# A change to a kernel

A Trainium2 kernel in Tile. Each change is traced through the code before it is run; then its result is given, and at the end why.

## The inputs

From the reference program:

~~~python
D_MODEL = 2048
BATCH = 1
SEQ = 256
DEPTH = 1
GRID_W = 64
CTX_LEN = 256
N_MOD = 6
SSD_HEAD_DIM = 64
SSD_HEADS = 32
SSD_WIDTH = SSD_HEADS * SSD_HEAD_DIM
SSD_GROUPS = 4
SSD_HPG = SSD_HEADS // SSD_GROUPS
SSD_STATE = 128
SSD_BC = SSD_GROUPS * SSD_STATE
SSD_CHUNK = 128
CONV_W = 4
CONV_PAD_LEFT = 2
LRU_WIDTH = D_MODEL
LRU_HEADS = 16
LRU_HEAD_DIM = LRU_WIDTH // LRU_HEADS
LRU_C = 8.0
FFN_HIDDEN = ((8 * D_MODEL + 2) // 3 + 255) // 256 * 256
IN_SIZES = (SSD_WIDTH, SSD_WIDTH, SSD_BC, SSD_BC, 2 * SSD_HEADS, LRU_WIDTH, LRU_WIDTH)
IN_COLS = sum(IN_SIZES)
IN_SPLITS = tuple(int(s) for s in np.cumsum(IN_SIZES)[:-1])
EPS = 1e-6
kernel_name = "hybrid_ssd_rglru_prefix_dit_block"
_first_inputs = setup_inputs
_narrow_inputs = setup_inputs
~~~

The reference program's inputs, by name, type and shape:

~~~text
x: float32 [1, 256, 2048]
c: float32 [1, 2048]
ctx: float32 [1, 256, 2048]
c_ctx: float32 [2048]
w_ada: float32 [1, 2048, 12288]
b_ada: float32 [1, 12288]
norm_mix: float32 [1, 2048]
norm_ffn: float32 [1, 2048]
w_in: float32 [1, 2048, 9280]
ssd_conv_w: float32 [1, 4, 3072]
ssd_conv_b: float32 [1, 3072]
ssd_dt_bias: float32 [1, 2, 32]
ssd_a_log: float32 [1, 2, 32]
ssd_d: float32 [1, 32]
ssd_norm: float32 [1, 2048]
w_out_ssd: float32 [1, 2048, 2048]
lru_conv_w: float32 [1, 4, 2048]
lru_conv_b: float32 [1, 2048]
lru_w_a: float32 [1, 2, 16, 128, 128]
lru_b_a: float32 [1, 2, 2048]
lru_w_x: float32 [1, 2, 16, 128, 128]
lru_b_x: float32 [1, 2, 2048]
lru_lambda: float32 [1, 2, 2048]
w_out_lru: float32 [1, 2048, 2048]
w_gate: float32 [1, 2048, 4096]
b_gate: float32 [1, 4096]
w_o: float32 [1, 2048, 2048]
ffn_w13: float32 [1, 2048, 11264]
ffn_w2: float32 [1, 5632, 2048]
final_norm: float32 [2048]
~~~

## The kernel

This version passes the check below. Parts that the changes do not touch are left out, as marked.

~~~python
# ... lines 1 to 3 stand in the diff
from concourse import mybir
from concourse._compat import with_exitstack
F32 = mybir.dt.float32
F32R = mybir.dt.float32r
AF = mybir.ActivationFunctionType
ALU = mybir.AluOpType
PSUM = bass.MemoryType.PSUM
P = 128
D = 2048
KT = D // P
T = 256
NH = 32
NG = 4
GRID_W = 64
ROWS = T // GRID_W
FH = 5632
FT = FH // P
# ... lines 21 to 26 stand in the diff
    ("lba", 32), ("lbx", 32), ("lam", 32), ("bgate", 32), ("c", 16), ("cc", 16),
]
COL = {}
_n = 0
for _k, _w in _COLS:
    COL[_k] = _n
# ... lines 33 to 46 stand in the diff
    cp = ctx.enter_context(tc.tile_pool(name="cp", bufs=1))
    wp = ctx.enter_context(tc.tile_pool(name="wp", bufs=4))
    tp = ctx.enter_context(tc.tile_pool(name="tp", bufs=2))
    big = ctx.enter_context(tc.tile_pool(name="big", bufs=1))
    pp = ctx.enter_context(tc.tile_pool(name="pp", bufs=2, space=PSUM))
    V = cp.tile([P, NCOL], F32, name="V")
    nc.sync.dma_start(V, vec)
    K = cp.tile([P, 3 * P + 2], F32, name="K")
    nc.sync.dma_start(K, cst)
    ident, mU, mL, sel = K[:, 0:P], K[:, P:2 * P], K[:, 2 * P:3 * P], K[:, 3 * P:3 * P + 2]
    DV = cp.tile([64, 2], F32, name="DV")
# ... lines 58 to 63 stand in the diff
    def col(name, i=0, n=1):
        o = COL[name] + i
        return V[:, o:o + n]
    T1 = big.tile([P, KT, 2 * T], F32R, name="T1")
    T2 = big.tile([P, KT, 2 * T], F32R, name="T2")
    yD = tc.dram_tile([KT, P, T], F32, name="yD")
# ... lines 70 to 75 stand in the diff
        return ps_tile("mm", name, 3)
    def lru_ps(name):
        return ps_tile("lru", name, 2)
    def ssd_ps(name):
        return ps_tile("ssd", name, 3)
# ... lines 81 to 87 stand in the diff
        dve.tensor_tensor(b, a, a, ALU.mult)
        dve.tensor_scalar(c, b, 1.0 / 17, None, ALU.mult)
        for k in (15, 13, 11, 9, 7, 5, 3):
            dve.scalar_tensor_tensor(c, c, 1.0 / k, b, ALU.add, ALU.mult)
        dve.scalar_tensor_tensor(a, c, 1.0, a, ALU.add, ALU.mult)
        dve.tensor_scalar(b, x, 0.0, None, ALU.max)
        dve.scalar_tensor_tensor(dst, a, 2.0, b, ALU.mult, ALU.add)
    def prep(job):
        job.w = []
        for k0 in range(0, job.kts, KP):
            n = min(KP, job.kts - k0)
            raw = wp.tile([P, KP, P], F32, tag="raw", name="raw", bufs=4)
            nc.sync.dma_start(raw[:, :n, :job.m], job.src[:, k0:k0 + n, :])
            if job.m < P:
                dve.memset(raw[:, :n, job.m:], 0.0)
            h = wp.tile([P, KP, P], F32R, tag="wh", name="wh", bufs=4)
            l = wp.tile([P, KP, P], F32R, tag="wl", name="wl", bufs=4)
# ... lines 105 to 110 stand in the diff
        for k in range(job.kts):
            h, l = job.w[k // KP]
            wh, wl = h[:, k % KP, :], l[:, k % KP, :]
            s, e = k == 0, k == last
            if job.mode == "both":
                pe.matmul(ps, wh, T1[:, k, :], start=s, stop=False)
                pe.matmul(ps, wh, T2[:, k, :], start=False, stop=False)
                pe.matmul(ps, wl, T1[:, k, :], start=False, stop=e)
            elif job.mode == "lat":
                pe.matmul(ps[:, :T], wh, T1[:, k, :T], start=s, stop=False)
                pe.matmul(ps[:, :T], wh, T2[:, k, :T], start=False, stop=False)
                pe.matmul(ps[:, :T], wl, T1[:, k, :T], start=False, stop=e)
            else:
                a = job.act(k)
                pe.matmul(ps, wh, a, start=s, stop=False, skip_group_check=True)
# ... lines 126 to 139 stand in the diff
        dve.tensor_tensor(t, ps[:, :T], t, ALU.add)
        return t
    def split(dst, src):
        act.copy(dst[:, :T], src)
# ... lines 144 to 206 stand in the diff
            act.copy(pad[:, 1, 2:2 + T], ps[:, T:])
        else:
            act.copy(pad[:, :nseq, 2:2 + T], ps[:, :nseq * T].rearrange("p (s t) -> p s t", s=nseq))
# ... lines 210 to 218 stand in the diff
    def gate_job(n):
# ... lines 220 to 281 stand in the diff
        wt = sd["wt"] = dk.tile([P, 7, 64], F32, name="wt")
        dec = sd["dec"] = dk.tile([P, 64], F32, name="dec")
        with tc.tile_pool(name="dp", bufs=1) as dp:
            x, t0, t1, t2, dt = (dp.tile([64, 2 * T], F32, name=f"dt{i}") for i in range(5))
# ... lines 286 to 292 stand in the diff
            on = ones[:64]
            o2 = t0
            dve.memset(o2, 1.0)
            ac = dp.tile([64, T], F32, name="ac")
            ex = dp.tile([64, P + T], F32, name="ex")
            f, b = slice(0, 32), slice(32, 64)
            def scan(o, i, n, pr):
                dve.tensor_tensor_scan(o, o2[pr, :n], i, 0.0, ALU.mult, ALU.add)
# ... lines 301 to 304 left out
            dve.memset(ex, 0.0)
            scan(ex[f, 0:P - 1][:, ::-1], da[f, 1:P][:, ::-1], P - 1, f)
            scan(ex[b, 1:P], da[b, P:2 * P - 1], P - 1, b)
            scan(ex[f, P:P + T - 1][:, ::-1], da[f, T + 1:2 * T][:, ::-1], T - 1, f)
            scan(ex[b, P + 1:P + T], da[b, T:2 * T - 1], T - 1, b)
# ... lines 310 to 316 stand in the diff
            pt = ssd_ps("pt")
            for i, src in enumerate((dt[:, 0:P], dt[:, P:T], ac[:, 0:P], ac[:, P:T],
                                     ex[:, 0:P], ex[:, P:2 * P], ex[:, 2 * P:])):
                pe.transpose(pt[:, 64 * i:64 * i + 64], src, ident[:64, :64])
            act.copy(wt.rearrange("p a b -> p (a b)"), pt[:, :7 * 64])
            dg = dp.tile([64, 64], F32, name="dg")
            dve.tensor_scalar(dg[f], ident[f, :64], ac[f, P - 1:P], None, ALU.mult)
# ... lines 324 to 335 stand in the diff
        def f(ps):
            gp = sd["gp"]
            Cm = sd["C"] = gp.tile([P, T], F32, tag="C", name="Cm", bufs=2)
            conv(ps, Cm.unsqueeze(1), col("cw", 4 * (20 + g), 4), col("cb", 20 + g), 1)
            sd["XS"] = gp.tile([P, 4, 2 * T], F32, tag="XS", name="XS", bufs=2)
        return f
    def xs_evac(g, t):
        def f(ps):
# ... lines 344 to 429 stand in the diff
                    for e in range(2):
# ... lines 431 to 485 stand in the diff
            act.activation(acc, t, AF.Square)
        else:
            act.activation(q, t, AF.Square)
            dve.tensor_tensor(acc, acc, q, ALU.add)
    def total_rstd(acc, name):
# ... lines 491 to 549 stand in the diff
            t = halves(ps, "wo")
# ... lines 551 to 574 stand in the diff
    def ffn_jobs(n):
# ... lines 576 to 606 stand in the diff
        return np.asarray(inputs[n])
    def ktiles(w):
        k, n = w.shape
        return w.reshape(k // P, P, n // P, P).transpose(2, 1, 0, 3)
    def chan(v, *lead):
        v = np.asarray(v)
        return v.reshape(-1, P).T
    w_in = a("w_in")[0]
    z, xs, bc, dt, xr, yr = np.split(w_in, [2048, 4096, 5120, 5184, 7232], axis=1)
    w_ada = a("w_ada")[0]
    sh, sc = w_ada[:, :D], w_ada[:, D:2 * D]
    def ada(w):
# ... lines 619 to 634 left out
    x = a("x")[0].T.reshape(KT, P, T)
    cx = a("ctx")[0].T.reshape(KT, P, T)
    wa, wx = a("lru_w_a")[0], a("lru_w_x")[0]
    return [
        np.concatenate([x, cx], axis=2).transpose(1, 0, 2),
# ... lines 640 to 646 stand in the diff
        ktiles(a("ffn_w13")[0]), ktiles(a("ffn_w2")[0]),
    ]
def kernel(**inputs):
    import numpy as _np
    import concourse.bacc as _bacc
    import concourse.tile as _tile
    from concourse import mybir as _mybir
# ... lines 654 to 656 left out
    for i, a in enumerate(_layout(inputs)):
        a = _np.ascontiguousarray(a)
        arrays[f"in_{i}_dram"] = a
        args.append(nc.dram_tensor(f"in_{i}_dram", a.shape, _mybir.dt.from_np(a.dtype), kind="ExternalInput").ap())
    args.append(nc.dram_tensor("out_0_dram", (P, KT, T), F32, kind="ExternalOutput").ap())
# ... lines 662 to 666 left out
~~~

## The check

Each version is built for the chip and then run in the instruction-level simulator with its race detector on. The run must end, and the outputs must be finite and agree with the reference within bounds. A version can fail by a data race, a semaphore race, a deadlock, NaN or inf, wrong values, a read of memory that it has not written, or a refusal by the build. The simulator fills memory that was never written with NaN and refuses most reads of bytes that still belong to an earlier tile. Tile gives a tile its slot at its first write; tiles of one tag take their slots in the order in which the code first writes them, while other ready work may be reordered; a deadlock over slots is found when the kernel is built.

## Change 1, to the kernel above

~~~diff
--- before.py
+++ after.py
@@ -1,3 +1,4 @@
+from collections import deque
 from contextlib import ExitStack
 import concourse.bass as bass
 import concourse.tile as tile
@@ -21,6 +22,7 @@
 EPS = 1e-6
 LRU_C = 8.0
 KP = 8
+N0 = 7
 _COLS = [
     ("nmix", 16), ("nffn", 16), ("fnorm", 16), ("ssdn", 16), ("bada", 96),
     ("cw", 96), ("cb", 24), ("dsk", 16), ("lcw", 64), ("lcb", 16),
@@ -33,14 +35,15 @@
     _n += _w
 NCOL = _n
 class Job:
-    def __init__(self, src, kts, mode, act, evac, m=P):
+    def __init__(self, src, kts, mode, act, evac, m=P, pre=None):
         self.src, self.kts, self.mode, self.act, self.evac, self.m = src, kts, mode, act, evac, m
+        self.pre = pre
         self.w = None
 @with_exitstack
 def hybrid_block(
     ctx: ExitStack, tc: tile.TileContext,
     xT, crow, vec, dtv, cst, w_ada_m, w_ada_r,
-    w_xr, w_xs, w_bc, w_dt, w_yr, w_z, w_gate, lru_w, w_os, w_ol, w_o, w13, w2, out,
+    w_x0, w_xr, w_xs, w_bc, w_dt, w_yr, w_z, w_gate, lru_w, w_os, w_ol, w_o, w13, w2, out,
 ):
     nc = tc.nc
     act, dve, pe = nc.scalar, nc.vector, nc.tensor
@@ -58,6 +61,7 @@
     nc.sync.dma_start(DV, dtv)
     ones = cp.tile([P, P], F32, name="ones")
     dve.memset(ones, 1.0)
+    junk = cp.tile([P, 1], F32, name="junk")
     epsb = cp.tile([P, 2], F32, name="epsb")
     dve.memset(epsb[:, 0:1], EPS)
     dve.memset(epsb[:, 1:2], 1e-30)
@@ -70,6 +74,13 @@
     rD = tc.dram_tile([KT, P, T], F32, name="rD")
     gD = tc.dram_tile([2 * KT, P, T], F32, name="gD")
     acD = tc.dram_tile([2, 2, NH, P], F32, name="acD")
+    prev = [None]
+    def fn(dst, src, func, **kw):
+        i = act.activation(dst, src, func, **kw).ins
+        if prev[0] is not None:
+            tc.add_manual_dep(i, prev[0].name, mybir.DependencyInfo(
+                mybir.DependencyClass.NoSync, mybir.DependencyReason.DATA), reason="table order")
+        prev[0] = i
     def ps_tile(tag, name, bufs):
         return pp.tile([P, 2 * T], F32, tag=tag, name=name, bufs=bufs)
     def mm_ps(name):
@@ -81,7 +92,7 @@
     def log1p_exp(dst, x, tmp):
         a, b, c = tmp
         dve.scalar_tensor_tensor(a, x, -1.0, x, ALU.mult, ALU.min)
-        act.activation(a, a, AF.Exp)
+        fn(a, a, AF.Exp)
         dve.tensor_scalar(b, a, 2.0, None, ALU.add)
         dve.reciprocal(c, b)
         dve.tensor_tensor(a, a, c, ALU.mult)
@@ -105,6 +116,8 @@
             act.copy(h[:, :n], raw[:, :n])
             dve.tensor_sub(l[:, :n], raw[:, :n], h[:, :n].bitcast(F32))
             job.w.append((h, l))
+        if job.pre:
+            job.pre()
     def product(job):
         ps = mm_ps("ps")
         last = job.kts - 1
@@ -126,14 +139,25 @@
                 pe.matmul(ps[:, T:], wl, a[:, :T], start=False, stop=e, skip_group_check=True)
         job.w = None
         job.evac(ps)
-    def run(jobs, ahead=2):
-        for j in jobs[:ahead]:
-            if j.w is None:
-                prep(j)
+    bg = deque()
+    def run(jobs, ahead=2, after=(), ada=(), every=1):
+        line = list(jobs) + list(after)
+        ada = deque(ada)
         for i, j in enumerate(jobs):
-            if i + ahead < len(jobs) and jobs[i + ahead].w is None:
-                prep(jobs[i + ahead])
+            for a in line[i:i + ahead + 1]:
+                if a.w is None:
+                    prep(a)
             product(j)
+            if i % every == every - 1 and ada:
+                ada_rest(ada.popleft())
+            for _ in range(2 if len(bg) > 7 else 1):
+                if bg:
+                    bg.popleft()()
+        for n in ada:
+            ada_rest(n)
+    def flush():
+        while bg:
+            bg.popleft()()
     def halves(ps, name):
         t = tp.tile([P, T], F32, tag="hv", name=name, bufs=4)
         act.copy(t, ps[:, T:])
@@ -144,63 +168,96 @@
         dve.tensor_sub(dst[:, T:], src, dst[:, :T].bitcast(F32))
     def rstd_of(ps, n, name):
         r = tp.tile([P, n], F32, tag="rstd", name=name, bufs=1)
-        act.activation(r, ps[:, :n], AF.Sqrt, bias=epsb[:, 0:1], scale=1.0 / D)
+        fn(r, ps[:, :n], AF.Sqrt, bias=epsb[:, 0:1], scale=1.0 / D)
         dve.reciprocal(r, r)
         return r
     MA = cp.tile([P, 4, KT], F32, name="MA")
-    SL = cp.tile([P, 32], F32, name="SL")
+    SL = cp.tile([P, 3, 32], F32, name="SL")
     with tc.tile_pool(name="st", bufs=1) as sp:
         X = sp.tile([P, KT, 2 * T], F32, name="X")
         for q in range(4):
             nc.sync.dma_start(X[:, 4 * q:4 * q + 4, :], xT[:, 4 * q:4 * q + 4, :])
         C = sp.tile([P, KT, 32], F32, name="C")
         dve.memset(C, 0.0)
-        act.activation(C[:, :, 0], col("c", 0, KT), AF.Silu)
-        act.activation(C[:, :, 1], col("cc", 0, KT), AF.Silu)
+        fn(C[:, :, 0], col("c", 0, KT), AF.Silu)
+        fn(C[:, :, 1], col("cc", 0, KT), AF.Silu)
         lt = [sp.tile([P, 32], F32, name=f"lt{i}") for i in range(4)]
         dve.tensor_scalar(lt[3], col("lam", 0, 32), -1.0, None, ALU.mult)
-        log1p_exp(SL, lt[3], lt[:3])
-        dve.tensor_scalar(SL, SL, -LRU_C, None, ALU.mult)
-        ssq = lru_ps("ssq")
-        for k in range(KT):
+        log1p_exp(lt[3], lt[3], lt[:3])
+        for i, m in enumerate((-LRU_C, -2 * LRU_C, LRU_C)):
+            dve.tensor_scalar(SL[:, i, :], lt[3], m, None, ALU.mult)
+        acc = sp.tile([P, 2 * T], F32, name="acc")
+        act.activation(acc, X[:, 0, :], AF.Square)
+        for k in range(1, KT):
             sq = sp.tile([P, 2 * T], F32, tag="sq", name="sq", bufs=2)
             act.activation(sq, X[:, k, :], AF.Square)
-            pe.matmul(ssq, ones, sq, start=k == 0, stop=k == KT - 1)
+            dve.tensor_tensor(acc, acc, sq, ALU.add)
+        ssq = lru_ps("ssq")
+        pe.matmul(ssq, ones, acc, start=True, stop=True)
         r1 = rstd_of(ssq, 2 * T, "r1")
-        for k in range(KT):
-            dve.tensor_tensor(X[:, k, :], X[:, k, :], r1, ALU.mult)
-        for j in range(KT):
-            pa = ssd_ps("pa")
+        ras = {}
+        def ada_mix(j):
+            pa = lru_ps("pa")
             for q in range(4):
-                w = sp.tile([P, 4, 2 * P], F32, tag="wa", name="wa", bufs=5)
+                w = sp.tile([P, 4, 2 * P], F32, tag="wa", name="wa", bufs=7)
                 nc.sync.dma_start(w, w_ada_m[j, :, 4 * q:4 * q + 4, :])
                 for g in range(4):
                     pe.matmul(pa[32 * g:32 * g + 32, :2 * P], C[:, 4 * q + g, :], w[:, g, :],
                               start=q == 0, stop=q == 3, tile_position=(0, 32 * g))
-            ra = sp.tile([P, 2 * P], F32, tag="ra", name="ra", bufs=2)
+            ra = ras[j] = sp.tile([P, 2 * P], F32, tag="ra", name="ra", bufs=3)
             act.copy(ra, pa[:, :2 * P])
+        def modulated(j):
+            dve.tensor_tensor(X[:, j, :], X[:, j, :], r1, ALU.mult)
+            ra = ras.pop(j)
             pb = lru_ps("pb")
-            pe.matmul(pb[:, 0:2], ra[:, :P], sel, start=True, stop=True)
-            pe.matmul(pb[:, 2:4], ra[:, P:], sel, start=True, stop=True)
-            dve.tensor_scalar(MA[:, 2:4, j], pb[:, 2:4], col("bada", j), None, ALU.add)
-            dve.tensor_scalar(MA[:, 0:2, j], pb[:, 0:2], col("bada", KT + j), 1.0, ALU.add, ALU.add)
-            dve.tensor_scalar(MA[:, 0:2, j], MA[:, 0:2, j], col("nmix", j), None, ALU.mult)
-            tt = sp.tile([P, 2 * T], F32, tag="tt", name="tt", bufs=2)
+            pe.transpose(pb[:, :P], ra[:, :P], ident)
+            pe.transpose(pb[:, P:2 * P], ra[:, P:], ident)
+            m = sp.tile([P, 2, 2], F32, tag="m", name="m", bufs=2)
+            dve.tensor_reduce(m, pb[:, :2 * P].rearrange("p (s g w) -> p s w g", s=2, g=4)[:, :, 0:2, :],
+                              mybir.AxisListType.X, ALU.add)
+            dve.tensor_scalar(MA[:, 2:4, j], m[:, 1, :], col("bada", j), None, ALU.add)
+            dve.tensor_scalar(m[:, 0, :], m[:, 0, :], col("bada", KT + j), 1.0, ALU.add, ALU.add)
+            dve.tensor_scalar(MA[:, 0:2, j], m[:, 0, :], col("nmix", j), None, ALU.mult)
+            tt = sp.tile([P, 2 * T], F32, tag="sq", name="tt", bufs=2)
             for s in range(2):
                 sl = slice(s * T, s * T + T)
                 sc, sh = MA[:, s, j:j + 1], MA[:, 2 + s, j:j + 1]
                 act.activation(T1[:, j, sl], X[:, j, sl], AF.Identity, bias=sh, scale=sc)
                 dve.tensor_scalar(tt[:, sl], X[:, j, sl], sc, sh, ALU.mult, ALU.add)
             dve.tensor_sub(T2[:, j, :], tt, T1[:, j, :].bitcast(F32))
+        ps0 = [mm_ps("ps0") for _ in range(3)] + [lru_ps("ps0")] + [ssd_ps("ps0") for _ in range(3)]
+        def slice_prep(k):
+            raw = wp.tile([P, KP, P], F32, tag="raw", name="raw0", bufs=4)
+            nc.sync.dma_start(raw[:, :N0], w_x0[k])
+            h = wp.tile([P, KP, P], F32R, tag="wh", name="wh0", bufs=4)
+            l = wp.tile([P, KP, P], F32R, tag="wl", name="wl0", bufs=4)
+            act.copy(h[:, :N0], raw[:, :N0])
+            dve.tensor_sub(l[:, :N0], raw[:, :N0], h[:, :N0].bitcast(F32))
+            return h, l
+        ada_mix(0)
+        ada_mix(1)
+        modulated(0)
+        for k in range(KT):
+            h, l = slice_prep(k)
+            if k + 2 < KT:
+                ada_mix(k + 2)
+            if k + 1 < KT:
+                modulated(k + 1)
+            for n in range(N0):
+                pe.matmul(ps0[n], h[:, n, :], T1[:, k, :], start=k == 0, stop=False)
+                pe.matmul(ps0[n], h[:, n, :], T2[:, k, :], start=False, stop=False)
+                pe.matmul(ps0[n], l[:, n, :], T1[:, k, :], start=False, stop=k == KT - 1)
     ap_stack = ExitStack()
     ap = ap_stack.enter_context(tc.tile_pool(name="ap", bufs=1))
-    pads = [ap.tile([P, 2, T + 4], F32, name=f"pad{i}") for i in range(2)]
-    for p_ in pads:
-        dve.memset(p_, 0.0)
-    npad = [0]
+    sq1 = ap.tile([P, T], F32, name="sq1")
+    pads = []
+    def new_pads(pool, n):
+        pads[:] = [pool.tile([P, 2, T + 4], F32, name=f"pad{i}") for i in range(n)]
+        for p_ in pads:
+            dve.memset(p_, 0.0)
     def conv(ps, dst, w, b, nseq, colmajor=False):
-        pad = pads[npad[0] % 2]
-        npad[0] += 1
+        pad = pads[0]
+        pads.append(pads.pop(0))
         if colmajor:
             act.copy(pad[:, 0, 2:2 + T].rearrange("p (c r) -> p r c", r=ROWS),
                      ps[:, :T].rearrange("p (r c) -> p r c", r=ROWS))
@@ -210,9 +267,25 @@
         dve.tensor_scalar(dst, pad[:, :nseq, 0:T], w[:, 0:1], b, ALU.mult, ALU.add)
         for k in range(1, 4):
             dve.scalar_tensor_tensor(dst, pad[:, :nseq, k:k + T], w[:, k:k + 1], dst, ALU.mult, ALU.add)
+    MR = cp.tile([P, 64], F32, name="MR")
+    MP = cp.tile([P, 64, 2], F32, name="MP")
+    sc = cp.tile([P, D], F32, name="sc")
+    nc.sync.dma_start(sc, crow.partition_broadcast(P))
+    fn(sc, sc, AF.Silu)
+    def ada_rest(n):
+        for h in range(2):
+            raw = wp.tile([P, KP, P], F32, tag="raw", name="rawa", bufs=4)
+            rv = raw.rearrange("p a b -> p (a b)")
+            nc.sync.dma_start(rv, w_ada_r[n, :, h * 1024:h * 1024 + 1024])
+            dve.scalar_tensor_tensor(rv, rv, 1.0, sc[:, h * 1024:h * 1024 + 1024], ALU.mult, ALU.mult,
+                                     accum_out=MP[:, n, h:h + 1])
+        if n % 16 == 15:
+            s = slice(n - 15, n + 1)
+            dve.tensor_tensor(MR[:, s], MP[:, s, 0], MP[:, s, 1], ALU.add)
+            dve.tensor_tensor(MR[:, s], MR[:, s], col("bada", 32 + n - 15, 16), ALU.add)
     def gate_evac(n):
         def f(ps):
-            t = ap.tile([P, T], F32, tag="gt", name="gt", bufs=3)
+            t = ap.tile([P, T], F32, tag="ld", name="gt", bufs=4)
             act.copy(t, ps[:, :T])
             nc.gpsimd.dma_start(gD[n], t)
         return f
@@ -220,62 +293,76 @@
         return Job(w_gate[n], KT, "lat", None, gate_evac(n))
     lru_stack = ExitStack()
     lp = lru_stack.enter_context(tc.tile_pool(name="lp", bufs=1))
+    new_pads(lp, 3)
     xcs = {}
     def lru_batch(tiles):
-        n = len(tiles)
-        R = lp.tile([P, 2, 2, 2 * T], F32, tag="R", name="R")
-        I = lp.tile([P, 2, 2, 2 * T], F32, tag="I", name="I")
-        A = lp.tile([P, 2, 2, 2 * T], F32, tag="A", name="A")
-        E = lp.tile([P, 2, 2, 2 * T], F32, tag="E", name="E")
-        for a, t in enumerate(tiles):
-            w = lp.tile([P, 4, P], F32, tag="lw", name="lw", bufs=2)
-            nc.gpsimd.dma_start(w, lru_w[t])
-            for d in range(2):
-                for g, (dst, bn) in enumerate(((R, "lba"), (I, "lbx"))):
-                    ps = lru_ps("lg")
-                    pe.matmul(ps, w[:, 2 * d + g, :], xcs[t], start=True, stop=True)
-                    act.activation(dst[:, a, d, :], ps, AF.Sigmoid, bias=col(bn, 16 * d + t))
-        ls = cp.tile([P, 2, 2, 2], F32, tag="ls", name="ls", bufs=2)
-        for a, t in enumerate(tiles):
-            for d in range(2):
-                s = SL[:, 16 * d + t:16 * d + t + 1]
-                dve.tensor_scalar(ls[:, a, d, 0:1], s, 2.0, None, ALU.mult)
-                dve.tensor_scalar(ls[:, a, d, 1:2], s, -1.0, None, ALU.mult)
-                act.activation(A[:, a, d, :], R[:, a, d, :], AF.Exp, scale=s)
-                act.activation(E[:, a, d, :], R[:, a, d, :], AF.Exp, scale=ls[:, a, d, 0:1])
-                act.activation(R[:, a, d, :], R[:, a, d, :], AF.Tanh, scale=ls[:, a, d, 1:2])
-        dve.scalar_tensor_tensor(E, E, 1.0, R, ALU.add, ALU.mult)
-        act.activation(E, E, AF.Sqrt, bias=epsb[:, 1:2])
-        for a, t in enumerate(tiles):
-            dve.tensor_tensor(I[:, a], I[:, a], xcs[t].unsqueeze(1).broadcast_to([P, 2, 2 * T]), ALU.mult)
-        dve.tensor_tensor(I, I, E, ALU.mult)
-        for a, t in enumerate(tiles):
-            lat, con = slice(0, T), slice(T, 2 * T)
-            dve.tensor_tensor_scan(R[:, a, 0, con], A[:, a, 0, con], I[:, a, 0, con], 0.0, ALU.mult, ALU.add)
-            dve.tensor_tensor_scan(R[:, a, 0, lat], A[:, a, 0, lat], I[:, a, 0, lat],
-                                   R[:, a, 0, 2 * T - 1:2 * T], ALU.mult, ALU.add)
-            dve.tensor_tensor_scan(R[:, a, 1, ::-1], A[:, a, 1, ::-1], I[:, a, 1, ::-1], 0.0, ALU.mult, ALU.add)
-            ro = lp.tile([P, T], F32, tag="ro", name="ro", bufs=2)
-            dve.tensor_tensor(ro.rearrange("p (r c) -> p c r", r=ROWS),
-                              R[:, a, 0, lat].rearrange("p (c r) -> p c r", r=ROWS),
-                              R[:, a, 1, lat].rearrange("p (c r) -> p c r", r=ROWS), ALU.add)
-            nc.gpsimd.dma_start(rD[t], ro)
-            del xcs[t]
+        st = {}
+        def gates(a):
+            def f():
+                if a == 0:
+                    st["R"] = lp.tile([P, 2, 2, 2 * T], F32, tag="R", name="R")
+                    st["I"] = lp.tile([P, 2, 2, 2 * T], F32, tag="I", name="I")
+                t = tiles[a]
+                w = lp.tile([P, 4, P], F32, tag="lw", name="lw", bufs=2)
+                nc.gpsimd.dma_start(w, lru_w[t])
+                for d in range(2):
+                    for g, (dst, bn) in enumerate((("R", "lba"), ("I", "lbx"))):
+                        ps = lru_ps("lg")
+                        pe.matmul(ps, w[:, 2 * d + g, :], xcs[t], start=True, stop=True)
+                        fn(st[dst][:, a, d, :], ps, AF.Sigmoid, bias=col(bn, 16 * d + t))
+            return f
+        def decays():
+            R = st["R"]
+            A = st["A"] = lp.tile([P, 2, 2, 2 * T], F32, tag="A", name="A")
+            E = st["E"] = lp.tile([P, 2, 2, 2 * T], F32, tag="E", name="E")
+            for a, t in enumerate(tiles):
+                for d in range(2):
+                    n = 16 * d + t
+                    fn(A[:, a, d, :], R[:, a, d, :], AF.Exp, scale=SL[:, 0, n:n + 1])
+                    fn(E[:, a, d, :], R[:, a, d, :], AF.Exp, scale=SL[:, 1, n:n + 1])
+                    fn(R[:, a, d, :], R[:, a, d, :], AF.Tanh, scale=SL[:, 2, n:n + 1])
+            dve.scalar_tensor_tensor(E, E, 1.0, R, ALU.add, ALU.mult)
+            I = st["I"]
+            for a, t in enumerate(tiles):
+                dve.tensor_tensor(I[:, a], I[:, a], xcs[t].unsqueeze(1).broadcast_to([P, 2, 2 * T]), ALU.mult)
+        def scans():
+            R, I, A, E = (st[k] for k in "RIAE")
+            fn(E, E, AF.Sqrt, bias=epsb[:, 1:2])
+            dve.tensor_tensor(I, I, E, ALU.mult)
+            for a, t in enumerate(tiles):
+                lat, con = slice(0, T), slice(T, 2 * T)
+                dve.tensor_tensor_scan(R[:, a, 0, con], A[:, a, 0, con], I[:, a, 0, con], 0.0, ALU.mult, ALU.add)
+                dve.tensor_tensor_scan(R[:, a, 0, lat], A[:, a, 0, lat], I[:, a, 0, lat],
+                                       R[:, a, 0, 2 * T - 1:2 * T], ALU.mult, ALU.add)
+                dve.tensor_tensor_scan(R[:, a, 1, ::-1], A[:, a, 1, ::-1], I[:, a, 1, ::-1], 0.0, ALU.mult, ALU.add)
+                ro = lp.tile([P, T], F32, tag="ro", name="ro", bufs=2)
+                dve.tensor_tensor(ro.rearrange("p (r c) -> p c r", r=ROWS),
+                                  R[:, a, 0, lat].rearrange("p (c r) -> p c r", r=ROWS),
+                                  R[:, a, 1, lat].rearrange("p (c r) -> p c r", r=ROWS), ALU.add)
+                nc.gpsimd.dma_start(rD[t], ro)
+                del xcs[t]
+        return [gates(0), gates(1), decays, scans]
     def xr_evac(t):
         def f(ps):
-            xc = lp.tile([P, 2 * T], F32, tag="xc", name="xc", bufs=4)
+            xc = lp.tile([P, 2 * T], F32, tag="xc", name="xc", bufs=7)
             conv(ps, xc.rearrange("p (s t) -> p s t", s=2), col("lcw", 4 * t, 4), col("lcb", t), 2, colmajor=True)
             xcs[t] = xc
             if t % 2:
-                lru_batch([t - 1, t])
+                bg.extend(lru_batch([t - 1, t]))
         return f
+    for t in range(N0):
+        xr_evac(t)(ps0[t])
+    ng = iter(range(2 * KT))
+    def gates_next(n):
+        return [gate_job(next(ng)) for _ in range(n)]
     jobs = []
-    for t in range(KT):
-        jobs.append(Job(w_xr[t], KT, "both", None, xr_evac(t)))
-        if t % 2:
-            jobs.append(gate_job(t // 2))
+    for t in range(N0, KT):
+        jobs += gates_next(2)
+        jobs.append(Job(w_xr[t - N0], KT, "both", None, xr_evac(t)))
+    jobs += gates_next(4)
     sd = {}
     def dt_evac(ps):
+        flush()
         lru_stack.close()
         sd["stack"] = ExitStack()
         dk = sd["stack"].enter_context(tc.tile_pool(name="dk", bufs=1))
@@ -286,7 +373,7 @@
             act.activation(x, ps[:64, :], AF.Identity, bias=DV[:, 0:1])
             log1p_exp(dt, x, (t0, t1, t2))
             na = dp.tile([64, 1], F32, name="na")
-            act.activation(na, DV[:, 1:2], AF.Exp)
+            fn(na, DV[:, 1:2], AF.Exp)
             dve.tensor_scalar(na, na, -1.0, None, ALU.mult)
             da = x
             dve.tensor_scalar(da, dt, na, None, ALU.mult)
@@ -310,7 +397,7 @@
             for c in range(2):
                 for d, pr in enumerate((f, b)):
                     nc.gpsimd.dma_start(acD[c, d], ac[pr, c * P:c * P + P])
-            act.activation(ex, ex, AF.Exp)
+            fn(ex, ex, AF.Exp)
             dve.tensor_tensor(ex[f, 0:P], ex[f, 0:P], dt[f, 0:P], ALU.mult)
             dve.tensor_tensor(ex[b, 0:P], ex[b, 0:P], dt[b, P:2 * P], ALU.mult)
             dve.tensor_tensor(ex[:, P:], ex[:, P:], dt[:, T:], ALU.mult)
@@ -324,12 +411,13 @@
             dve.tensor_scalar(dg[b], ident[b, :64], ac[b, P:P + 1], None, ALU.mult)
             pd = ssd_ps("pd")
             pe.matmul(pd[:, :64], on, dg, start=True, stop=True)
-            act.activation(dec, pd[:, :64], AF.Exp)
+            fn(dec, pd[:, :64], AF.Exp)
         sd["gp"] = sd["stack"].enter_context(tc.tile_pool(name="gp", bufs=1))
+        new_pads(sd["gp"], 2)
     def bs_evac(g):
         def f(ps):
             gp = sd["gp"]
-            B = sd["B"] = gp.tile([P, 2 * T], F32, tag="B", name="B", bufs=2)
+            B = sd["B"] = gp.tile([P, 2 * T], F32, tag="B", name="B", bufs=1)
             conv(ps, B.rearrange("p (s t) -> p s t", s=2), col("cw", 4 * (16 + g), 4), col("cb", 16 + g), 2)
         return f
     def cs_evac(g):
@@ -344,86 +432,96 @@
             i = 4 * g + t
             conv(ps, sd["XS"][:, t, :].rearrange("p (s t) -> p s t", s=2), col("cw", 4 * i, 4), col("cb", i), 2)
             if t == 3:
-                ssd_group(g)
+                bg.extend(ssd_group(g))
         return f
     def ssd_group(g):
         gp, wt, dec = sd["gp"], sd["wt"], sd["dec"]
         B, Cm, XS = sd["B"], sd["C"], sd["XS"]
-        for t in (B, Cm, XS):
-            act.activation(t, t, AF.Silu)
-        pb = ssd_ps("pB")
-        for q in range(4):
-            pe.transpose(pb[:, q * P:q * P + P], B[:, q * P:q * P + P], ident)
-        Bt = gp.tile([P, 4, P], F32, tag="Bt", name="Bt")
-        act.copy(Bt.rearrange("p a b -> p (a b)"), pb)
-        pc = ssd_ps("pC")
-        for c in range(2):
-            s = slice(c * P, c * P + P)
-            pe.matmul(pc[:, s], B[:, s], Cm[:, s], start=True, stop=True)
-        U = gp.tile([P, 2, P], F32, tag="U", name="U")
-        L = gp.tile([P, 2, P], F32, tag="L", name="L")
-        pcv = pc[:, :T].rearrange("p (c i) -> p c i", c=2)
-        dve.tensor_tensor(U, pcv, mU.unsqueeze(1).broadcast_to([P, 2, P]), ALU.mult)
-        dve.tensor_tensor(L, pcv, mL.unsqueeze(1).broadcast_to([P, 2, P]), ALU.mult)
         hs = (slice(8 * g, 8 * g + 8), slice(32 + 8 * g, 32 + 8 * g + 8))
-        def weighted(ps, blk, d, name):
-            o = gp.tile([P, 8, 64], F32, tag="xw", name=name, bufs=4)
-            dve.tensor_tensor(o, ps.rearrange("p (h c) -> p h c", h=8),
-                              wt[:, blk, hs[d]].unsqueeze(2).broadcast_to([P, 8, 64]), ALU.mult)
-            return o.rearrange("p h c -> p (h c)")
-        xt, xl, xc = [], [], [[], []]
-        for q in range(4):
-            px = ssd_ps("px")
-            for t in range(4):
-                pe.transpose(px[:, t * P:t * P + P], XS[:, t, q * P:q * P + P], ident)
-            if q < 2:
-                o = gp.tile([P, 4 * P], F32, tag="xt", name="xt", bufs=2)
-                act.copy(o, px)
-                xt.append(o)
-                xl.append(weighted(px, 4, q, "xl"))
-            else:
-                for d in range(2):
-                    xc[d].append(weighted(px, 3 + q, d, "xc"))
-        S = [[None, None], [None, None]]
-        for d in range(2):
-            p0 = ssd_ps("p0")
-            pe.matmul(p0, Bt[:, 2, :], xc[d][0], start=True, stop=False)
-            pe.matmul(p0, Bt[:, 3, :], xc[d][1], start=False, stop=True)
-            s0 = gp.tile([P, 4 * P], F32, tag="s0", name="s0", bufs=2)
-            act.copy(s0, p0)
-            p1 = ssd_ps("p1")
-            pe.matmul(p1, Bt[:, d, :], xl[d], start=True, stop=True)
-            s1 = gp.tile([P, 4 * P], F32, tag="s1", name="s1", bufs=2)
-            dve.tensor_tensor(s1.rearrange("p (h c) -> p h c", h=8), s0.rearrange("p (h c) -> p h c", h=8),
-                              dec[:, hs[d]].unsqueeze(2).broadcast_to([P, 8, 64]), ALU.mult)
-            dve.tensor_tensor(s1, p1, s1, ALU.add)
-            S[d][d], S[1 - d][d] = s0, s1
-        for u in range(2):
-            ys = []
-            for t in range(2):
-                ys.append(gp.tile([P, T], F32, tag="yt", name="yt", bufs=3))
+        st = {}
+        def heads(t):
+            return t.rearrange("p (h c) -> p h c", h=8)
+        def head_scale(t, d):
+            return t[:, hs[d]].unsqueeze(2).broadcast_to([P, 8, 64])
+        def products():
+            for t in (B, Cm, XS):
+                fn(t, t, AF.Silu)
+            pb = ssd_ps("pB")
+            for q in range(4):
+                pe.transpose(pb[:, q * P:q * P + P], B[:, q * P:q * P + P], ident)
+            Bt = st["Bt"] = gp.tile([P, 4, P], F32, tag="Bt", name="Bt")
+            act.copy(Bt.rearrange("p a b -> p (a b)"), pb)
+            pc = ssd_ps("pC")
             for c in range(2):
+                s = slice(c * P, c * P + P)
+                pe.matmul(pc[:, s], B[:, s], Cm[:, s], start=True, stop=True)
+            U = st["U"] = gp.tile([P, 2, P], F32, tag="U", name="U")
+            L = st["L"] = gp.tile([P, 2, P], F32, tag="L", name="L")
+            pcv = pc[:, :T].rearrange("p (c i) -> p c i", c=2)
+            dve.tensor_tensor(U, pcv, mU.unsqueeze(1).broadcast_to([P, 2, P]), ALU.mult)
+            dve.tensor_tensor(L, pcv, mL.unsqueeze(1).broadcast_to([P, 2, P]), ALU.mult)
+        def tokens(qs):
+            def weighted(ps, blk, d):
+                o = gp.tile([P, 4 * P], F32, tag="xw", name="xw", bufs=3)
+                dve.tensor_tensor(heads(o), heads(ps), head_scale(wt[:, blk], d), ALU.mult)
+                return o
+            def f():
+                for q in qs:
+                    px = ssd_ps("px")
+                    for t in range(4):
+                        pe.transpose(px[:, t * P:t * P + P], XS[:, t, q * P:q * P + P], ident)
+                    if q < 2:
+                        o = st["xt", q] = gp.tile([P, 4 * P], F32, tag="xt", name="xt", bufs=2)
+                        act.copy(o, px)
+                        st["xl", q] = weighted(px, 4, q)
+                    else:
+                        for d in range(2):
+                            st["xc", d, q - 2] = weighted(px, 3 + q, d)
+            return f
+        def context_states():
+            for d in range(2):
+                p0 = ssd_ps("p0")
+                pe.matmul(p0, st["Bt"][:, 2, :], st["xc", d, 0], start=True, stop=False)
+                pe.matmul(p0, st["Bt"][:, 3, :], st["xc", d, 1], start=False, stop=True)
+                s0 = gp.tile([P, 4 * P], F32, tag="s0", name="s0", bufs=2)
+                act.copy(s0, p0)
+                st["S", d, d] = s0
+        def carried_states():
+            for d in range(2):
+                p1 = ssd_ps("p1")
+                pe.matmul(p1, st["Bt"][:, d, :], st["xl", d], start=True, stop=True)
+                s1 = gp.tile([P, 4 * P], F32, tag="s1", name="s1", bufs=2)
+                dve.tensor_tensor(heads(s1), heads(st["S", d, d]), head_scale(dec, d), ALU.mult)
+                dve.tensor_tensor(s1, p1, s1, ALU.add)
+                st["S", 1 - d, d] = s1
+        def unit(u, c):
+            def f():
+                if c == 0:
+                    for t in range(2):
+                        st["y", t] = gp.tile([P, T], F32, tag="yt", name="yt", bufs=2)
+                U, L = st["U"], st["L"]
+                h0 = 8 * g + 4 * u
                 cs = slice(c * P, c * P + P)
                 AC = gp.tile([P, 2, 4, P], F32, tag="AC", name="AC", bufs=2)
-                h0 = 8 * g + 4 * u
                 nc.gpsimd.dma_start(AC.rearrange("p d h i -> p d (h i)"),
                                     acD[c, :, h0:h0 + 4, :].rearrange("d h i -> d (h i)").partition_broadcast(P))
                 CE = gp.tile([P, 2, 4, P], F32, tag="CE", name="CE", bufs=1)
-                act.activation(CE, AC, AF.Exp)
+                fn(CE, AC, AF.Exp)
                 CEv = CE.rearrange("p d h i -> p (d h) i")
                 dve.tensor_tensor(CEv, CEv, Cm[:, cs].unsqueeze(1).broadcast_to([P, 8, P]), ALU.mult)
-                E = gp.tile([P, 4, P], F32, tag="E", name="E", bufs=2)
+                E = gp.tile([P, 4, P], F32, tag="E", name="E", bufs=1)
                 G = gp.tile([P, 4, P], F32, tag="G", name="G", bufs=1)
                 for h in range(4):
-                    hh = 8 * g + 4 * u + h
-                    hb = 32 + hh
-                    dve.tensor_scalar(E[:, h], AC[:, 0, h], wt[:, 2 + c, hh:hh + 1], None, ALU.subtract)
+                    hf, hb = h0 + h, 32 + h0 + h
+                    dve.tensor_scalar(E[:, h], AC[:, 0, h], wt[:, 2 + c, hf:hf + 1], None, ALU.subtract)
                     dve.scalar_tensor_tensor(E[:, h], AC[:, 1, h], wt[:, 2 + c, hb:hb + 1], E[:, h],
                                              ALU.subtract, ALU.min)
-                    dve.tensor_scalar(G[:, h], U[:, c], wt[:, c, hh:hh + 1], None, ALU.mult)
+                fn(E, E, AF.Exp)
+                for h in range(4):
+                    hf, hb = h0 + h, 32 + h0 + h
+                    dve.tensor_scalar(G[:, h], U[:, c], wt[:, c, hf:hf + 1], None, ALU.mult)
                     dve.scalar_tensor_tensor(G[:, h], L[:, c], wt[:, c, hb:hb + 1], G[:, h],
                                              ALU.mult, ALU.add)
-                act.activation(E, E, AF.Exp)
                 dve.tensor_tensor(G, G, E, ALU.mult)
                 for t in range(2):
                     py = ssd_ps("py")
@@ -431,55 +529,25 @@
                         h = 2 * t + e
                         xs = slice((4 * u + h) * 64, (4 * u + h) * 64 + 64)
                         o = py[64 * e:64 * e + 64, :P]
-                        pe.matmul(o, xt[c][:, xs], G[:, h], start=True, stop=False)
-                        pe.matmul(o, S[c][0][:, xs], CE[:, 0, h], start=False, stop=False)
-                        pe.matmul(o, S[c][1][:, xs], CE[:, 1, h], start=False, stop=True)
+                        pe.matmul(o, st["xt", c][:, xs], G[:, h], start=True, stop=False)
+                        pe.matmul(o, st["S", c, 0][:, xs], CE[:, 0, h], start=False, stop=False)
+                        pe.matmul(o, st["S", c, 1][:, xs], CE[:, 1, h], start=False, stop=True)
                     i = 4 * g + 2 * u + t
-                    dve.scalar_tensor_tensor(ys[t][:, cs], XS[:, 2 * u + t, cs], col("dsk", i), py[:, :P],
+                    dve.scalar_tensor_tensor(st["y", t][:, cs], XS[:, 2 * u + t, cs], col("dsk", i), py[:, :P],
                                              ALU.mult, ALU.add)
-            for t in range(2):
-                nc.gpsimd.dma_start(yD[4 * g + 2 * u + t], ys[t])
+                    if c:
+                        nc.gpsimd.dma_start(yD[i], st["y", t])
+            return f
+        return ([products, tokens((2, 3)), context_states, tokens((0, 1)), carried_states]
+                + [unit(u, c) for u in range(2) for c in range(2)])
     jobs.append(Job(w_dt, KT, "both", None, dt_evac, m=64))
-    ng = 8
+    jobs += gates_next(4)
     for g in range(NG):
         jobs.append(Job(w_bc[g], KT, "both", None, bs_evac(g)))
         jobs.append(Job(w_bc[4 + g], KT, "lat", None, cs_evac(g)))
         for t in range(4):
             jobs.append(Job(w_xs[4 * g + t], KT, "both", None, xs_evac(g, t)))
-            if g and t != 1:
-                jobs.append(gate_job(ng))
-                ng += 1
-    while ng < 32:
-        jobs.append(gate_job(ng))
-        ng += 1
-    run(jobs)
-    for k in range(KT):
-        dve.tensor_copy(T1[:, k, T:], T2[:, k, :T].bitcast(F32))
-    sd["stack"].close()
-    ap_stack.close()
-    qp = ctx.enter_context(tc.tile_pool(name="qp", bufs=1))
-    T3 = qp.tile([P, KT, 2 * T], F32R, name="T3")
-    sq1 = qp.tile([P, T], F32, name="sq1")
-    X2 = qp.tile([P, KT, T], F32, name="X2")
-    nc.sync.dma_start(X2, xT[:, :, :T])
-    sc = qp.tile([P, D], F32, name="sc")
-    nc.sync.dma_start(sc, crow.partition_broadcast(P))
-    act.activation(sc, sc, AF.Silu)
-    ld_stack = ExitStack()
-    ldp = ld_stack.enter_context(tc.tile_pool(name="ldp", bufs=4))
-    MR = cp.tile([P, 64], F32, name="MR")
-    MP = cp.tile([P, 64, 2], F32, name="MP")
-    def ada_rest(n):
-        for h in range(2):
-            raw = wp.tile([P, KP, P], F32, tag="raw", name="rawa", bufs=4)
-            rv = raw.rearrange("p a b -> p (a b)")
-            nc.sync.dma_start(rv, w_ada_r[n, :, h * 1024:h * 1024 + 1024])
-            dve.scalar_tensor_tensor(rv, rv, 1.0, sc[:, h * 1024:h * 1024 + 1024], ALU.mult, ALU.mult,
-                                     accum_out=MP[:, n, h:h + 1])
-        if n % 16 == 15:
-            s = slice(n - 15, n + 1)
-            dve.tensor_tensor(MR[:, s], MP[:, s, 0], MP[:, s, 1], ALU.add)
-            dve.tensor_tensor(MR[:, s], MR[:, s], col("bada", 32 + n - 15, 16), ALU.add)
+    jobs += gates_next(4)
     def square_sum(t, acc, first):
         q = tp.tile([P, T], F32, tag="sqt", name="sqt", bufs=2)
         if first:
@@ -491,59 +559,64 @@
         ps = lru_ps(name)
         pe.matmul(ps[:, :T], ones, acc, start=True, stop=True)
         return rstd_of(ps, T, name + "r")
-    def z_evac(i):
-        y = ldp.tile([P, T], F32, tag="ld", name="yl", bufs=4)
-        nc.gpsimd.dma_start(y, yD[i])
+    def loads(*srcs):
+        ts = []
+        def f():
+            for src in srcs:
+                t = ap.tile([P, T], F32, tag="ld", name="ldt", bufs=4)
+                nc.gpsimd.dma_start(t, src)
+                ts.append(t)
+        return ts, f
+    def z_job(i):
+        ys, pre = loads(yD[i])
         def f(ps):
             t = halves(ps, "zt")
-            act.activation(t, t, AF.Silu)
-            dve.tensor_tensor(t, t, y, ALU.mult)
+            fn(t, t, AF.Silu)
+            dve.tensor_tensor(t, t, ys[0], ALU.mult)
             square_sum(t, sq1, i == 0)
             g = col("ssdn", i)
             act.activation(T2[:, i, :T], t, AF.Copy, scale=g)
             dve.scalar_tensor_tensor(T2[:, i, T:], t, g, T2[:, i, :T].bitcast(F32), ALU.mult, ALU.subtract)
-        return f
-    def yr_evac(i):
-        r = ldp.tile([P, T], F32, tag="ld", name="rl", bufs=4)
-        nc.gpsimd.dma_start(r, rD[i])
+        return Job(w_z[i], KT, "packed", h_act, f, pre=pre)
+    def yr_job(i):
+        rs, pre = loads(rD[i])
         def f(ps):
             t = halves(ps, "yt")
-            act.activation(t, t, AF.Gelu_apprx_tanh)
-            dve.tensor_tensor(t, t, r, ALU.mult)
+            fn(t, t, AF.Gelu_apprx_tanh)
+            dve.tensor_tensor(t, t, rs[0], ALU.mult)
             split(T3[:, i, :], t)
-        return f
+        return Job(w_yr[i], KT, "packed", h_act, f, pre=pre)
     def h_act(k):
         return T1[:, k, :]
-    jobs = []
-    for i in range(KT):
-        jobs.append(Job(w_yr[i], KT, "packed", h_act, yr_evac(i)))
-    for i in range(KT):
-        def f(ps, i=i, g=z_evac(i)):
-            g(ps)
-            ada_rest(i)
-        jobs.append(Job(w_z[i], KT, "packed", h_act, f))
-    run(jobs)
+    z_jobs = [z_job(i) for i in range(KT)]
+    yr_jobs = [yr_job(i) for i in range(KT)]
+    run(jobs, after=z_jobs, ada=range(32), every=2)
+    for k in range(KT):
+        dve.tensor_copy(T1[:, k, T:], T2[:, k, :T].bitcast(F32))
+    run(z_jobs, after=yr_jobs)
     rs1 = total_rstd(sq1, "rs1")
+    flush()
+    sd["stack"].close()
+    qp = ctx.enter_context(tc.tile_pool(name="qp", bufs=1, side="right"))
+    T3 = qp.tile([P, KT, 2 * T], F32R, name="T3")
+    X2 = qp.tile([P, KT, T], F32, name="X2")
+    nc.sync.dma_start(X2, xT[:, :, :T])
     def mix_jobs(n):
-        gs = ldp.tile([P, T], F32, tag="ld", name="gsl", bufs=4)
-        gr = ldp.tile([P, T], F32, tag="ld", name="grl", bufs=4)
-        nc.gpsimd.dma_start(gs, gD[n])
-        nc.gpsimd.dma_start(gr, gD[KT + n])
+        gg, pre = loads(gD[n], gD[KT + n])
         st = {}
         def fs(ps):
-            act.activation(gs, gs, AF.Sigmoid, bias=col("bgate", n))
-            act.activation(gr, gr, AF.Sigmoid, bias=col("bgate", KT + n))
+            gs, gr = gg
+            fn(gs, gs, AF.Sigmoid, bias=col("bgate", n))
+            fn(gr, gr, AF.Sigmoid, bias=col("bgate", KT + n))
             st["o"] = t = halves(ps, "os")
             dve.tensor_tensor(t, t, rs1, ALU.mult)
             dve.tensor_tensor(t, t, gs, ALU.mult)
         def fr(ps):
             t, o = halves(ps, "or"), st["o"]
-            dve.tensor_tensor(t, t, gr, ALU.mult)
+            dve.tensor_tensor(t, t, gg[1], ALU.mult)
             dve.tensor_tensor(t, t, o, ALU.add)
             split(T1[:, n, :], t)
-            ada_rest(16 + 2 * n)
-            ada_rest(17 + 2 * n)
-        return [Job(w_os[n], KT, "packed", lambda k: T2[:, k, :], fs),
+        return [Job(w_os[n], KT, "packed", lambda k: T2[:, k, :], fs, pre=pre),
                 Job(w_ol[n], KT, "packed", lambda k: T3[:, k, :], fr)]
     def wo_evac(i):
         def f(ps):
@@ -551,24 +624,12 @@
             dve.scalar_tensor_tensor(X2[:, i, :], t, MR[:, i:i + 1], X2[:, i, :], ALU.mult, ALU.add)
             square_sum(X2[:, i, :], sq1, i == 0)
         return f
-    jobs = []
+    mixj = []
     for n in range(KT):
-        jobs += mix_jobs(n)
+        mixj += mix_jobs(n)
     for i in range(KT):
-        jobs.append(Job(w_o[i], KT, "packed", h_act, wo_evac(i)))
-    run(jobs)
-    rs2 = total_rstd(sq1, "rs2")
-    sg = cp.tile([P, KT], F32, name="sg")
-    dve.tensor_scalar(sg, MR[:, 32:48], 1.0, None, ALU.add)
-    dve.tensor_tensor(sg, sg, col("nffn", 0, KT), ALU.mult)
-    for k in range(KT):
-        t = tp.tile([P, T], F32, tag="hv", name="h2", bufs=4)
-        dve.tensor_tensor(t, X2[:, k, :], rs2, ALU.mult)
-        dve.tensor_scalar(t, t, sg[:, k:k + 1], MR[:, 16 + k:17 + k], ALU.mult, ALU.add)
-        split(T1[:, k, :], t)
-    ld_stack.close()
-    fp = ctx.enter_context(tc.tile_pool(name="fp", bufs=1))
-    T4 = fp.tile([P, FT - 2 * KT, 2 * T], F32R, name="T4")
+        mixj.append(Job(w_o[i], KT, "packed", h_act, wo_evac(i)))
+    run(yr_jobs, after=mixj, ada=range(32, 40), every=2)
     def f_act(k):
         t = (T2, T3, T4)[k // KT]
         return t[:, k % KT, :]
@@ -576,31 +637,48 @@
         st = {}
         def fg(ps):
             st["g"] = t = halves(ps, "fg")
-            act.activation(t, t, AF.Silu)
+            fn(t, t, AF.Silu)
         def fu(ps):
             t = halves(ps, "fu")
             dve.tensor_tensor(t, t, st["g"], ALU.mult)
             split(f_act(n), t)
-            if n < 16:
-                ada_rest(48 + n)
         return [Job(w13[n], KT, "packed", h_act, fg), Job(w13[FT + n], KT, "packed", h_act, fu)]
     def w2_evac(i):
         def f(ps):
             t = halves(ps, "w2")
             dve.scalar_tensor_tensor(X2[:, i, :], t, MR[:, 48 + i:49 + i], X2[:, i, :], ALU.mult, ALU.add)
-            square_sum(X2[:, i, :], sq1, i == 0)
+            square_sum(X2[:, i, :], sq2, i == 0)
+            act.activation(X2[:, i, :], X2[:, i, :], AF.Copy, scale=col("fnorm", i))
         return f
-    jobs = []
+    ffnj = []
     for n in range(FT):
-        jobs += ffn_jobs(n)
+        ffnj += ffn_jobs(n)
     for i in range(KT):
-        jobs.append(Job(w2[i], FT, "packed", f_act, w2_evac(i)))
-    run(jobs)
-    rs3 = total_rstd(sq1, "rs3")
+        ffnj.append(Job(w2[i], FT, "packed", f_act, w2_evac(i)))
+    run(mixj[:2 * KT], after=mixj[2 * KT:], ada=range(40, 44), every=8)
+    fn(junk, epsb[:, 0:1], AF.Sqrt)
+    run(mixj[2 * KT:], after=ffnj, ada=range(44, 48), every=3)
+    sg = cp.tile([P, KT], F32, name="sg")
+    dve.tensor_scalar(sg, MR[:, 32:48], 1.0, None, ALU.add)
+    dve.tensor_tensor(sg, sg, col("nffn", 0, KT), ALU.mult)
+    rs2 = total_rstd(sq1, "rs2")
     for k in range(KT):
-        dve.scalar_tensor_tensor(X2[:, k, :], X2[:, k, :], col("fnorm", k), rs3, ALU.mult, ALU.mult)
-        if k % 4 == 3:
-            nc.sync.dma_start(out[:, k - 3:k + 1, :], X2[:, k - 3:k + 1, :])
+        t = tp.tile([P, T], F32, tag="hv", name="h2", bufs=4)
+        dve.scalar_tensor_tensor(t, X2[:, k, :], sg[:, k:k + 1], rs2, ALU.mult, ALU.mult)
+        sh = MR[:, 16 + k:17 + k]
+        act.activation(T1[:, k, :T], t, AF.Identity, bias=sh)
+        dve.scalar_tensor_tensor(T1[:, k, T:], t, sh, T1[:, k, :T].bitcast(F32), ALU.add, ALU.subtract)
+    ap_stack.close()
+    fp = ctx.enter_context(tc.tile_pool(name="fp", bufs=1))
+    T4 = fp.tile([P, FT - 2 * KT, 2 * T], F32R, name="T4")
+    sq2 = fp.tile([P, T], F32, name="sq2")
+    run(ffnj[:2 * FT], after=ffnj[2 * FT:], ada=range(48, 64), every=5)
+    fn(junk, epsb[:, 0:1], AF.Sqrt)
+    run(ffnj[2 * FT:])
+    rs3 = total_rstd(sq2, "rs3")
+    for k in range(0, KT, 4):
+        dve.tensor_tensor(X2[:, k:k + 4, :], X2[:, k:k + 4, :], rs3.unsqueeze(1).broadcast_to([P, 4, T]), ALU.mult)
+        (nc.sync, nc.gpsimd)[k // 4 % 2].dma_start(out[:, k:k + 4, :], X2[:, k:k + 4, :])
 def _layout(inputs):
     import numpy as np
     def a(n):
@@ -640,7 +718,7 @@
         a("c")[0], vec, dtv, cst,
         np.concatenate([ada(sc), ada(sh)], axis=3),
         w_ada[:, 2 * D:].T.reshape(64, P, D),
-        ktiles(xr), ktiles(xs), ktiles(bc), dt.reshape(KT, P, 64).transpose(1, 0, 2),
+        xr[:, :N0 * P].reshape(KT, P, N0, P), ktiles(xr[:, N0 * P:]), ktiles(xs), ktiles(bc), dt.reshape(KT, P, 64).transpose(1, 0, 2),
         ktiles(yr), ktiles(z), ktiles(a("w_gate")[0]),
         np.stack([wa[0], wx[0], wa[1], wx[1]], axis=2).transpose(0, 1, 2, 3),
         ktiles(a("w_out_ssd")[0]), ktiles(a("w_out_lru")[0]), ktiles(a("w_o")[0]),
~~~

### Trace

1. The hunks in order.
 - `N0 = 7`, `Job.pre`, new operand `w_x0`.
 - `junk` in `cp`; `fn` chains table activations with NoSync edges.
 - `run` gains `after`, `ada`, `every` and the queue `bg`; `flush` added.
 - `SL` becomes [P,3,32]; the prologue sums squares in `acc`; `wa` 7 slots, `ra` 3, new `m`; `ps0` holds seven PSUM tiles.
 - Pads move to `lp` and `gp`; `sc` moves to `cp`; gate tiles take tag `ld`.
 - `lru_batch` and `ssd_group` return closures; `xc` 7 slots, `B` 1, `xw` 3, `yt` 2, `E` 1.
 - The gate jobs come from `gates_next`; `z_job`, `yr_job`, `mix_jobs` load through `pre`.
 - `qp` on the right side; `sq2` in `fp`; the final scaling and the layout of `w_x0` change.

2. SBUF, in bytes. `cp`: 2144+1544+8+512+4+8+256+384+256+512+8192+64 = 13884. `wp` 49152, `tp` 8192, `big` 65536. Base 136764.
 - `st`: 32768+2048+512+2048+4096+28672+3072+64 = 73280, total 210044.
 - `dk`+`gp`+`ap`: 2048+65600+5120 = 72768, total 209532.
 - End: `qp` 49152 and `fp` 25600, total 211516.
 The Trainium skill's SBUF page gives about 208 KiB usable, 212992 bytes. About 100 bytes of padding still leave room.

3. PSUM. `ps0` takes 3 `mm`, 1 `lru` and 3 `ssd` banks. Does one `lru` slot suffice for `pa` and `pb`? `ps0[3]` is first written at k=0, after `pa` 2 and `pb` 1. From then on `pa` is freed by `act.copy(ra, pa[:, :2 * P])` and `pb` by the reduce, one after the other. No `pb` needs a later `pa`. Closed.

4. `modulated`. The transposes put token column 32g+w of half s into `pb`; `[:, :, 0:2, :]` with a reduction over g gives m[s, w]. Half 0 is the scale, as `np.concatenate([ada(sc), ada(sh)], axis=3)` says, and `MA[:, 0:2]` takes `m[:, 0, :]`. One PSUM input on the vector engine is legal. `w_x0[k]` is [P, 7, P], matching `raw[:, :N0]`.

5. `xc` and `bg`. Tiles 0 to 6 fill seven slots and leave 12 closures. Job 0 pops gates of batch (0,1); job 1 pops `decays` and `scans`; job 2 is the projection of tile 7, whose `xc` takes the slot of `xc` 0, last read in that `decays`. In the middle, tile 11 needs the slot of `xc` 4, whose `decays` ran after tile 8. `R`, `I`, `A`, `E` have one slot each, and each batch's `scans` precedes the next `gates(0)`. `flush()` precedes `lru_stack.close()`. Closed.

6. `B` with one slot. After group 0 the queue is 9, pops 2, 7 left; the next five jobs take it to 2; group 1 brings 11 and pops two old units, leaving 9. Group 2's `bs_evac` then writes its `B` before group 1's `products` has been emitted. Is this a cycle? `products` of group 1 reads only group 1 tiles and follows earlier `fn` links; it does not wait on the new `B`. Other ready work may be reordered ahead of the blocked write, so no cycle follows from the code. `xw` is alike: the fourth tile waits for `xc` (0,0), read by the first `p0` matmul, which does not need the fourth.

7. `yD` reads. At the end of `run(jobs, ...)` four units of group 3 are left (10, 8, 6, 5, 4 over the last four jobs and the one before them). They are popped after z jobs 0 to 3. z job 12, whose `pre` reads `yD[12]`, is prepared at trip 10. Written first.

8. `gD` reads and writes. `gate_evac` is the only writer: `nc.gpsimd.dma_start(gD[n], t)`. `gD` has `2 * KT` = 32 rows. Which n are created? `ng = iter(range(2 * KT))` serves
 - `for t in range(N0, KT): jobs += gates_next(2)`: t = 7 to 15, 9 trips, 18 jobs, n = 0 to 17;
 - `jobs += gates_next(4)` before `sd = {}`: n = 18 to 21;
 - `jobs += gates_next(4)` after the `w_dt` job: n = 22 to 25;
 - `jobs += gates_next(4)` at function level after the group loop: n = 26 to 29.
 The sum is 30, against 32 in the kernel before, where `while ng < 32` drained the rest. That loop is removed. Does the last line sit in the group loop? Its indentation is that of `for g in range(NG):`, so it runs once; four runs would ask for 38 and exhaust the iterator.

9. Are rows 30 and 31 written elsewhere? No other printed line stores to `gD`; `gate_job` is called only from `gates_next`. The lines left out beside the scans stand in `dt_evac`, between the scans of the decay sums.

10. Are the rows read? `mix_jobs(n)` has `loads(gD[n], gD[KT + n])`, and `for n in range(KT)` makes n = 14 and 15 read `gD[30]` and `gD[31]`. Their `pre` runs when the jobs at positions 28 and 30 of `mixj` are prepared. Both DMAs read DRAM bytes that no instruction wrote, on every schedule. The tile then goes to `fn(gr, gr, AF.Sigmoid, ...)` and into `T1[:, 14, :]` and `T1[:, 15, :]`, which every `w_o` product contracts. With a NaN fill the whole result would be non-finite if the run got that far.

11. Remaining places. `ld` with 4 slots: two mix loads in use and two ahead. `MR` columns: 0 to 39 finish before mixing, 44 to 47 within the `w_o` run, and `n % 16 == 15` at 47 closes the block before `sg` reads 32:48; 48 to 63 finish in the FFN run before `w2_evac`. `T3`, `X2`, `T4` are bound before the jobs that use them run. `sq2` is first written by i = 0. The state keys `("S", d, d)` and `("S", 1 - d, d)` match the old indexing. None adds a fault.

12. Weighing. The slot orders of step 6 rest on reordering and show no cycle. The missing gate jobs are certain: rows 30 and 31 of `gD` are read without ever being written. The first thing met is that read; NaN downstream is its consequence. The forecast is a failure by a read of unwritten memory, with NaN as the other way in which the same fault could be reported.

Verdict before the run: it reads memory that it has not written, or goes out of bounds (chance of passing: 4 in 100).

### Result

The version produced NaN or inf.

~~~text
NonfiniteError: gD_88 has 32768 nan elements, 100%
~~~

## Trying a fix

Steps 8 to 10 found this fault. The 32768 NaN elements are one [P, T] row, 128 × 256, of `gD`, matching the never-written rows 30 and 31. Two more gate jobs must be queued; the last `gates_next(4)` leaves earlier queue order unchanged.

~~~diff
--- before.py
+++ after.py
@@ -548,5 +548,5 @@
         for t in range(4):
             jobs.append(Job(w_xs[4 * g + t], KT, "both", None, xs_evac(g, t)))
-    jobs += gates_next(4)
+    jobs += gates_next(6)
     def square_sum(t, acc, first):
         q = tp.tile([P, T], F32, tag="sqt", name="sqt", bufs=2)
~~~

The counts become 18 + 4 + 4 + 6 = 32, so every `gD` row is stored before `mix_jobs` loads it. The iterator is used exactly up. The run has 66 jobs, enough for 32 `ada` steps, and two more pops leave fewer group 3 units. No tile is added, so space is unchanged. The FFN part, which the failed run may not have reached, is the main remaining risk. Chance of passing: 91 in 100.

The patched version passed the check.

The run confirms that `jobs += gates_next(6)` cures the fault: 18 + 4 + 4 + 6 = 32 rows are stored before they are loaded. The patched version was not run on a chip. It gives up no part of the change. "No tile is added" is false: two more gate jobs bring two more `gt` tiles and their weight tiles, but in slots that exist already, so the space is unchanged.

## Why change 1 failed

The rule comes from the code and the check's NaN fill: each row of `gD` that is read must have a store. Before the change the `while ng < 32` loop created whatever gate jobs were still missing, however many the earlier lines had made; counted batches do not.

A chip would be harmed too: two gate tiles would be whatever DRAM held, and they feed `T1` and every `w_o` product (not run).

The trace in hindsight. The cause was reached. Steps 8 to 10 decided it. The trace named a read of unwritten memory first; the check reported the same read as NaN in `gD` itself, which step 12 gave as the other way.

Step 8 is false where it says "four runs would ask for 38": 26 jobs plus 16 are 42. Its conclusion, that the iterator would be exhausted, stands. Step 11 is false where it says that `MR` columns 0 to 39 finish before mixing: for columns 32 to 39 only the sums in `MP` are done by then, and `MR[:, 32:48]` is written at n = 47; nothing reads those columns before `sg`, so no fault follows.

The patched version keeps the one-slot `B`, the three-slot `xw` and the `bg` order up to the last gate jobs, so the question of step 6 about a slot cycle is settled for the build. Step 6 rested on the scheduler's freedom to reorder.

To carry over. When a loop that drains to a fixed total is replaced by counted batches, add up the batches and compare the sum with the rows that later code reads.
